# A change to a kernel

A Trainium2 kernel in raw Bass. Each change is traced through the code before it is run; then its result is given, and at the end why.

## The inputs

From the reference program:

~~~python
D_MODEL = 2048
BATCH = 1
SEQ = 256
DEPTH = 1
GRID_W = 64
MIX_WIDTH = D_MODEL
CONV_WIDTH = MIX_WIDTH // 2
NA_HEADS = 16
NA_HEAD_DIM = (MIX_WIDTH - CONV_WIDTH) // NA_HEADS
NA_WIDTH = NA_HEADS * NA_HEAD_DIM
CONV_KERNEL = 31
WIN_ROWS_MAX = 8
WIN_COLS = 16
D_FF = 4 * D_MODEL
IN_COLS = 2 * CONV_WIDTH + 3 * NA_WIDTH
RMS_EPS = 1e-6
LN_EPS = 1e-5
NEG_INF = -1e30
MLA_HEADS = 16
Q_LORA = 512
KV_LORA = 512
QK_NOPE = 128
QK_ROPE = 64
V_HEAD = 128
QK_HEAD = QK_NOPE + QK_ROPE
ROPE_THETA = 10000.0
Q_BLOCK = 128
SGU_WIDTH = D_MODEL
SGU_GROUPS = 8
SGU_GROUP_DIM = SGU_WIDTH // SGU_GROUPS
CHUNK = 128
PEER_HEADS = 8
N_KEYS = 128
N_EXPERTS = N_KEYS * N_KEYS
PEER_TOPK = 16
KEY_DIM = 128
TOKEN_BLOCK = 128
EPS = 1e-6
OFF_CQ = Q_LORA
OFF_CKV = OFF_CQ + KV_LORA
OFF_KPE = OFF_CKV + QK_ROPE
OFF_SGU = OFF_KPE + 2 * SGU_WIDTH
IN_COLS_2 = OFF_SGU + 2 * D_MODEL
_drawn_inputs = setup_inputs
def setup_inputs(seed=0):
    out = dict(first_inputs(seed))
    for name, value in second_inputs(seed + 1).items():
        if name != "x":
            out[name + "_2"] = value
    return out
def setup_inputs(seed=0):
    import zlib
    import numpy as np
    out = dict(_drawn_inputs(seed))
    spreads = {}
    factors = {'b_dw': 3.148,
     'conv_ln_b': 4.581,
     'rpb': 6.706,
     'g_norm1_2': 2.685,
     'g_q_a_2': 8.0,
     'g_kv_a_2': 5.564,
     'sgu_ln_g_2': 5.312,
     'sgu_ln_b_2': 26.381,
     'b_spatial_2': 3.853,
     'b_gate_2': 22.818,
     'g_norm2_2': 8.0}
    for name, (base, spread) in spreads.items():
        noise = np.random.default_rng([zlib.crc32(name.encode()), seed]).standard_normal(out[name].shape)
        drawn = base * np.exp(spread * noise) if base else spread * noise
        out[name] = __import__('jax').numpy.asarray(drawn.astype(out[name].dtype))
    for name, factor in factors.items():
        out[name] = (out[name] * factor).astype(out[name].dtype)
    return out
~~~

## The kernel

This version passes the check below. Parts that the changes do not touch are left out, as marked.

~~~python
from contextlib import ExitStack
import concourse.bass as bass
import numpy as np
from concourse import mybir
F32 = mybir.dt.float32
F32R = mybir.dt.float32r
I32 = mybir.dt.int32
U32 = mybir.dt.uint32
ACT = mybir.ActivationFunctionType
ALU = mybir.AluOpType
AX = mybir.AxisListType
P = 128
T = 256
NH = T // P
D = 2048
DC = D // P
CW = D // 2
CC = CW // P
TAPS = 31
PADT = T + TAPS - 1
HEADS, HD = 16, 64
GRID_W, WR, WC = 64, 8, 16
ROWS = T // GRID_W
FF = 4 * D
QUARTERS = FF // D
LORA, NOPE, ROPE, VH = 512, 128, 64, 128
QK = NOPE + ROPE
LC = LORA // P
GROUPS, GD = 8, 256
PH, NKEYS, TOPK = 8, 128, 16
PICKS = PH * TOPK
RING = 4
KPE_W = 256
GR = 8
NEG = -1e30
C_ID, C_NA, C_CAUSAL, C_TRIL, C_FREQ, C_IOTA = 0, 128, 384, 512, 640, 672
C_KEPT = 688
C_ALL = 800
VECS = [("pre_mix_g", DC), ("pre_mlp_g", DC), ("g_norm1_2", DC), ("g_norm2_2", DC), ("conv_ln_g", CC),
        ("conv_ln_b", CC), ("b_dw", CC), ("g_q_a_2", LC), ("g_kv_a_2", LC), ("b_spatial_2", GROUPS)]
VEC_AT = {}
_at = 0
for _name, _n in VECS:
    VEC_AT[_name] = _at
    _at += _n
VEC_ROWS = _at
# ... lines 47 to 52 left out
    window = np.where((key >= start) & (key < start + WC), 0.0, NEG)
# ... lines 54 to 56 left out
    half = ROPE // 2
# ... lines 58 to 72 left out
class Core:
    def __init__(self, nc, ctx):
        self.nc, self.stage = nc, 0
        self.past = []
        self.tiles = 0
        self.outs = 0
        self.ahead = 0
        self.paired = 0
        def sem(name):
            return ctx.enter_context(nc.semaphore(name))
        self.at = (nc.sbuf_base + 31) // 32 * 32
        sb = self.place
        self.const = sb("const", [P, C_KEPT])
        self.vec = sb("vec", [P, VEC_ROWS])
        self.small = sb("small", [P, 64])
        self.ring = sb("ring", [P, RING, 4, 512])
        self.wh = sb("wh", [P, 2, 4, 512], F32R)
        self.wl = sb("wl", [P, 2, 4, 512], F32R)
        self.x = sb("x", [P, NH, D])
        self.th = sb("th", [P, DC, T], F32R)
        self.tl = sb("tl", [P, DC, T], F32R)
        self.ps = ctx.enter_context(nc.psum_tensor("ps", [P, 8, 512], F32))
        self.landed = [sem(f"slab_landed{i}") for i in range(RING)]
        self.high_ready = sem("high_ready")
        self.low_ready = sem("low_ready")
        self.slabs_used = sem("slabs_used")
        self.outs_free = sem("outs_free")
        self.factor = self.small[:, 40:42]
        self.ident = self.const[:, C_ID:C_ID + P]
        self.arena = self.at
    def place(self, name, shape, dt=F32, at=None):
        at = self.at if at is None else self.arena + at
        size = 4 * int(np.prod(shape[1:]))
        self.at = at + (size + 31) // 32 * 32
        return self.nc.alloc_sbuf_tensor_at(name, shape, dt, offset=at)
    def scratch(self, at, *buffers):
        self.at = self.arena + at
        return [self.place(f"{b[0]}_{self.stage}", *b[1:]) for b in buffers]
    def v(self, name, chunk=0, n=1):
        return self.vec[:, VEC_AT[name] + chunk:VEC_AT[name] + chunk + n]
    def new(self, *names):
        self.stage += 1
        sems = [self.nc.alloc_semaphore(f"{n}_{self.stage}") for n in names]
        self.past += sems
        return sems
# ... lines 118 to 121 left out
            def _(pool):
                first = 0
                for n in range(1, len(ids) + 1):
                    if n == len(ids) or ids[n] != ids[n - 1] + 1:
                        pool.sem_clear(range(ids[first], ids[n - 1] + 1))
                        first = n
# ... lines 128 to 130 left out
    def load_slab(self, sp, dma, tile, i, first=False):
        if not first:
            sp.wait_ge(self.low_ready, (tile - 1) * (2 * RING) + (2 * i + 2))
        src = dma(i)
        if isinstance(src, tuple):
            for n in range(2):
                sp.dma_start(self.ring[:, i, :, n * T:(n + 1) * T], src[n]).then_inc(self.landed[i], 16)
            return
        sp.dma_start(self.ring[:, i, :, 0:src.shape[-1]], src).then_inc(self.landed[i], 16)
    def split_high(self, act, tile, i, w=512):
        act.wait_ge(self.landed[i], tile * 16 + (self.paired * 16 + 16))
        act.wait_ge(self.slabs_used, tile * RING + (i + 1))
        for two in (slice(0, 2), slice(2, 4)):
            self.nc.scalar.copy(self.wh[:, i % 2, two, 0:w], self.ring[:, i, two, 0:w]).then_inc(self.high_ready, 1)
    def split_low(self, dve, tile, i, w=512):
        for part, two in enumerate((slice(0, 2), slice(2, 4))):
            dve.wait_ge(self.high_ready, tile * (2 * RING) + (2 * i + part + 1))
            self.nc.vector.tensor_tensor(self.wl[:, i % 2, two, 0:w], self.ring[:, i, two, 0:w],
                                         self.wh[:, i % 2, two, 0:w].bitcast(F32), ALU.subtract).then_inc(self.low_ready, 1)
    def multiply_slab(self, pe, tile, i, out, th, tl, chunk, start, stop, w=512):
        mm = self.nc.tensor.matmul
# ... lines 152 to 163 left out
def tile_view(w, col, width=512):
    rows = w.rearrange("(s c p) n -> s p c n", c=4, p=P)
    def slab(i):
        return rows[i, :, :, bass.ds(col, width)]
    return slab
# ... lines 169 to 180 left out
def dense(core, name, n, source, evacuate, nexts, w=512, dve_slab=None, before=None,
          act_tile=None, dve_tile=None, act_slab=None, pool_part=None, after_slab=None, pe_slab=None, block=None, p0=0):
    nc, base, outs = core.nc, core.tiles, core.outs
    split = core.ahead
    core.ahead = 1 if nexts is not None else 0
# ... lines 186 to 192 left out
        block = block or local.enter_context(nc.Block())
# ... lines 194 to 263 left out
            def _(pool):
                pool_part(pool)
# ... lines 266 to 289 left out
def transpose_split(core, src, chunks, hi, lo, sems, scale=None):
    nc = core.nc
    turned, high, low = sems
    def psum(c):
        return core.ps[:, 4 + c % 4, 0:T]
    def pe_part(pe, first=0, end=chunks):
        for c in range(first, end):
            if c >= 4:
                pe.wait_ge(low, c - 3)
            for half in range(NH):
                last = nc.tensor.transpose(psum(c)[:, half * P:(half + 1) * P],
                                           src[:, half, c * P:(c + 1) * P], core.ident)
            last.then_inc(turned, 1)
    def act_part(act, first=0, end=chunks):
        for c in range(first, end):
            act.wait_ge(turned, c + 1)
            kw = {} if scale is None else {"scale": scale(c)}
            nc.scalar.activation(hi[:, c, :], psum(c), ACT.Copy, **kw).then_inc(high, 1)
    def dve_part(dve):
        for c in range(chunks):
            dve.wait_ge(high, c + 1)
            h = hi[:, c, :].bitcast(F32)
            if scale is None:
                nc.vector.tensor_tensor(lo[:, c, :], psum(c), h, ALU.subtract).then_inc(low, 1)
            else:
                nc.vector.scalar_tensor_tensor(out=lo[:, c, :], in0=psum(c), scalar=scale(c), in1=h,
                                               op0=ALU.mult, op1=ALU.subtract).then_inc(low, 1)
    return pe_part, act_part, dve_part
def rms_factor(nc, dve, step, ms, out, tmp, width, eps, mean_ready, rooted, k):
    nc.vector.tensor_scalar(ms, ms, 1.0 / width, eps, ALU.mult, ALU.add).then_inc(mean_ready, 1)
    dve.wait_ge(rooted, k)
    step(nc.vector.reciprocal(out, tmp))
    step(nc.vector.tensor_tensor(tmp, out, out, ALU.mult))
    step(nc.vector.tensor_tensor(tmp, tmp, ms, ALU.mult))
    step(nc.vector.tensor_scalar(tmp, tmp, -0.5, 1.5, ALU.mult, ALU.add))
    step(nc.vector.tensor_tensor(out, out, tmp, ALU.mult))
def newton_root(nc, step, ms, out, tmp):
    step(nc.vector.reciprocal(out, tmp))
    step(nc.vector.tensor_tensor(tmp, out, out, ALU.mult))
# ... lines 329 to 368 stand in the diff
    ms, rf, tmp, parts, parts_x = (core.small[:, a:b] for a, b in ((0, 2), (2, 4), (4, 6), (16, 24), (24, 32)))
    steps, mean_ready, rooted, x_ready, x_turned, x_high, x_low, x_sums = core.new(
        "dve_steps", "mean_ready", "rooted", "x_ready", "x_turned", "x_high", "x_low", "x_sums")
    parity = 0
    def bank(c):
        return core.ps[:, 4 + c % 4, 0:T]
# ... lines 375 to 380 left out
        def _(sp):
            for i in range(RING):
                core.load_slab(sp, nexts, base + 1, i)
    @block.tensor
    def _(pe):
        def turn(c):
            if c % 4 == 0:
                pe.wait_ge(x_ready, c // 2 + 2)
            if c >= 4:
                pe.wait_ge(x_low, c - 3)
            for half in range(NH):
                last = nc.tensor.transpose(bank(c)[:, half * P:(half + 1) * P], x[:, half, c * P:(c + 1) * P], core.ident)
            last.then_inc(x_turned, 1)
# ... lines 394 to 447 left out
    def _(dve):
        step = Steps(dve, steps)
# ... lines 450 to 457 left out
        def low(q):
# ... lines 459 to 463 left out
        for when in gained_when:
            dve.wait_ge(*when)
        mean(parts)
        dve.wait_ge(rooted, 1)
# ... lines 468 to 475 left out
        dve.wait_ge(x_sums, 2 * 4)
        mean(parts_x)
        dve.wait_ge(rooted, 2)
# ... lines 479 to 528 stand in the diff
        core.local = local
        pe_part, act_part, dve_part = transpose_split(core, src, chunks, hi, lo,
                                                      core.new("turned", "high", "low"), scale)
        block = local.enter_context(nc.Block())
# ... lines 533 to 535 left out
def mlp_stage(core, block, w_up, w_down, gain_row, gains, total, gained, nexts, scratch, junk):
    nc, base, outs = core.nc, core.tiles - 1, core.outs - 1
    parts = core.small[:, 16:24]
# ... lines 539 to 541 left out
    done, core.ahead, LAST = RING + core.ahead, 1, QUARTERS - 1
# ... lines 543 to 546 left out
    with ExitStack() as local:
        core.local = local
        cleared, squared, turned, f_high, f_low, gains_in, added, summed, scaled = core.new(
# ... lines 550 to 570 left out
            def turn(q, n):
                pe.wait_ge(squared, q * (2 * NT) + 2 * n + 2)
                pe.wait_ge(f_low, q * (2 * NT) + 2 * n + 2)
                for half in range(NH):
                    for j in range(4):
                        last = nc.tensor.transpose(core.ps[:, 4 + half, j * P:(j + 1) * P],
                                                   square[:, n % 2, half, j * P:(j + 1) * P], core.ident)
                    last.then_inc(turned, 1)
# ... lines 579 to 631 left out
        def _(pool):
            nc.gpsimd.memset(total[:], 0.0).then_inc(cleared, 1)
            with pool.Fori(0, QUARTERS) as q:
                for n in range(NT):
                    pool.wait_ge(core.outs_free, (q * (2 * NT) + (outs + n)) * 2 + 6)
                    for half in range(NH):
                        r = relu[:, n % 2, half, :]
                        nc.gpsimd.tensor_tensor(square[:, n % 2, half, :], r, r, ALU.mult).then_inc(squared, 1)
# ... lines 640 to 689 left out
def load_biases(sp, rpb, bias, biases_in, n):
    row, k = n // ROWS, n % ROWS
    half, r = row // (P // GRID_W), row % (P // GRID_W)
    src = bass.AP(rpb.tensor, (WR - 1 + k - row) * (2 * WC - 1) + WC - GRID_W,
# ... lines 694 to 708 left out
def mixing_source(w_in, w_out, s):
    t, r = mixing_slab(s)
    if t < PAIR_TILES:
        at = (0 if t < 4 else 2 * CW) + t % 4 * T
        return tile_view(w_in, at, T)(r), tile_view(w_in, at + CW, T)(r)
# ... lines 714 to 725 stand in the diff
        "conv_low", "stat_steps")
    (qk_turned, qk_laid, scored, masked, peaked, exps, inverted, evened, probs_turned, probs_laid, mixed, a_high, a_low) = core.new(
        "qk_turned", "qk_laid", "scored", "masked", "peaks_ready", "exps_ready", "inverted", "probs_even", "probs_turned",
        "probs_laid", "mixed", "attended_high", "attended_low")
    gains_in, summed, scaled = core.new("gain_rows_in", "squares_summed", "branch_scaled")
    biases_in = (upper_biases_in, lower_biases_in)
    parts = core.small[:, 16:24]
# ... lines 733 to 741 left out
    def bank(t, half):
        return core.ps[:, 2 * (t % 2) + half, :]
    def chunks(z, g):
        return z[:, 4 * g:4 * g + 4, :]
    def mix_bank(g):
# ... lines 747 to 752 stand in the diff
    @block.sync
    def _(sp):
# ... lines 755 to 760 stand in the diff
            if s < 2 * RING:
                some_biases(ROWS + 2 * (s - RING), 2)
            elif s < 3 * RING:
                some_biases(2 * ROWS + s - RING, 1)
            if s == IN_SLABS + RING:
                sp.wait_ge(silu, 2)
                sp.dma_start(b.gains[:], gain_row.partition_broadcast(P)).then_inc(gains_in, 16)
        for i in range(RING):
            core.load_slab(sp, nexts, base + MIX_TILES, i)
    @block.gpsimd
    def _(pool):
# ... lines 772 to 789 stand in the diff
            for c in range(2):
                for half in range(NH):
                    last = turn(core.ps[:, 4, c * T + half * P:c * T + (half + 1) * P],
                                b.raw[:, t % 2, half, T + c * P:T + (c + 1) * P], core.ident)
            last.then_inc(gated_turned, 1)
# ... lines 795 to 813 stand in the diff
            pe.wait_ge(probs_laid, h)
            for k in range(NH):
# ... lines 816 to 819 left out
        def weigh_values(g):
            pe.wait_ge(*evacuated(8 + g // 2))
            pe.wait_ge(probs_laid, 4 * g + 4)
# ... lines 823 to 829 stand in the diff
                pe.wait_ge(var_in, 1)
            for h in range(4 * g, 4 * g + 4):
                at, c = h % 2 * HD, h // 2 % 2
# ... lines 833 to 836 left out
        def sum_conv(p):
            pe.wait_ge(ones_in, 1)
            pe.wait_ge(taps, 2 * TAPS * (p + 1))
# ... lines 840 to 843 left out
        def sum_squares():
            for c in range(CC):
# ... lines 846 to 855 stand in the diff
            if s in (5, 9, 13, 17):
                turn_gated(s // RING - 1)
            if 23 <= s < 23 + HEADS:
# ... lines 859 to 866 left out
                sum_squares()
            if 38 <= s < 42:
# ... lines 869 to 876 stand in the diff
                    if t >= 2:
                        act.wait_ge(gated_turned, t - 1)
                    nc.scalar.activation(b.raw[:, t % 2, half, T:], bank(t, half)[:, T:], ACT.Sigmoid,
                                         scale=f).then_inc(gates_ready, 1)
                elif t < 8:
                    if t < 6:
                        act.wait_ge(gated_turned, t - 1)
                    else:
                        act.wait_ge(qk_turned, 2 * (t - 5))
                    nc.scalar.activation(b.raw[:, t % 2, half, :], bank(t, half), ACT.Copy, scale=f).then_inc(core.outs_free, 1)
                else:
                    nc.scalar.activation(b.v[:, half, (t - 8) * 512:(t - 7) * 512], bank(t, half), ACT.Copy,
                                         scale=f).then_inc(core.outs_free, 1)
        def lay_gated(t):
            act.wait_ge(gated_turned, t + 1)
            nc.scalar.copy(b.ut[:, 2 * t:2 * t + 2, side:side + T],
# ... lines 893 to 899 stand in the diff
        def exponents(h):
            act.wait_ge(peaked, h + 1)
            for half in range(NH):
                nc.scalar.activation(b.s[:, h % 2, half, :], b.s[:, h % 2, half, :], ACT.Exp,
                                     bias=b.peak[:, h % 2, half:half + 1],
                                     accum_out=b.total[:, h, half:half + 1]).then_inc(exps, 1)
        def squares_of_conv():
            for g in range(2):
                act.wait_ge(centred, g + 1)
                nc.scalar.activation(chunks(b.sq, g), chunks(b.xc, g), ACT.Square).then_inc(squared, 1)
        def sigmoids():
            for c in range(CC):
                act.wait_ge(normed, c // 4 + 1)
                nc.scalar.activation(b.raw_sq[:, c, :], b.xc[:, c, :], ACT.Sigmoid, scale=core.v("conv_ln_g", c),
                                     bias=core.v("conv_ln_b", c)).then_inc(sig, 1)
# ... lines 915 to 917 left out
        def attended_high(g):
            act.wait_ge(mixed, g + 1)
            nc.scalar.copy(core.th[:, CC + 2 * g:CC + 2 * g + 2, :], mix_bank(g)).then_inc(a_high, 1)
# ... lines 921 to 925 left out
        def sums(t):
            act.wait_ge(*used(t))
            if t > IN_TILES:
                act.wait_ge(core.outs_free, (t + outs) * 2 + 4)
            square(t, 1).then_inc(summed, 1)
            act.wait_ge(scaled, t - IN_TILES + 1)
# ... lines 932 to 939 stand in the diff
                lay_gated(s // RING - 1)
            if 22 <= s < 38 and s % RING in (2, 3):
# ... lines 942 to 946 left out
            if s == laid_at[-1] + 4:
                act.wait_ge(var_in, 1)
                nc.scalar.activation(ROOT, VAR, ACT.Sqrt).then_inc(rooted, 1)
# ... lines 950 to 962 left out
        nc.scalar.activation(core.small[:, 60:61], core.ident[:, 0:1], ACT.Sqrt)
        sums(MIX_TILES - 1)
# ... lines 965 to 970 stand in the diff
                o = b.raw[:, t % 2, half, T:]
                nc.vector.scalar_tensor_tensor(out=o, in0=bank(t, half)[:, 0:T], scalar=core.factor[:, half:half + 1], in1=o,
                                               op0=ALU.mult, op1=ALU.mult).then_inc(core.outs_free, 1)
        def some_taps(n0, n1):
            for n in range(n0, n1):
                c, k = work[n]
                if k == 0:
                    dve.wait_ge(pads, 2)
                    dve.wait_ge(gated_laid, c // 2 + 1)
                else:
                    dve.wait_ge(taps, n - 1)
# ... lines 982 to 986 left out
                                                          op0=ALU.mult, op1=ALU.add)
                ins_.then_inc(taps, 1)
# ... lines 989 to 995 stand in the diff
            o = b.s[:, h % 2].rearrange("p a (r k) -> p (a r) k", k=GRID_W)
            i = core.ps[:, 5, :].rearrange("p (r k) -> p r k", k=GRID_W)
            nc.vector.scalar_tensor_tensor(out=o, in0=i, scalar=scale, in1=m, op0=ALU.mult, op1=ALU.add).then_inc(masked, 1)
            dve.wait_ge(masked, h + 1)
            nc.vector.tensor_reduce(b.peak[:, h % 2, :], b.s[:, h % 2], AX.X, ALU.max, negate=True).then_inc(peaked, 1)
# ... lines 1001 to 1036 left out
        def conv_low(g):
            dve.wait_ge(c_high, g + 1)
            tt(chunks(core.tl, g), chunks(b.conv, g), chunks(core.th, g).bitcast(F32), ALU.subtract).then_inc(c_low, 1)
        def attended_low(g):
            dve.wait_ge(a_high, g + 1)
            c = slice(CC + 2 * g, CC + 2 * g + 2)
            tt(core.tl[:, c, :], mix_bank(g), core.th[:, c, :].bitcast(F32), ALU.subtract).then_inc(a_low, 1)
        def branch_scale(t):
            if t == IN_TILES:
                dve.wait_ge(gains_in, 16)
            dve.wait_ge(*used(t))
            tt(b.mix[:, 0, cols(t)], bank(t, 0), b.gains[:, cols(t)], ALU.mult).then_inc(scaled, 1)
# ... lines 1049 to 1056 stand in the diff
                variance()
            if 24 <= s < 24 + HEADS:
# ... lines 1059 to 1102 left out
    outs = core.outs
# ... lines 1104 to 1107 left out
    squares, = core.scratch(junk, ("junk", [P, 4, LORA]))
# ... lines 1109 to 1111 left out
    ms, rf, tmp = core.small[:, 0:4], core.small[:, 4:8], core.small[:, 8:12]
    freq = core.const[:, C_FREQ:C_FREQ + 32]
    def bank(c):
        return core.ps[:, 4 + c % 4, 0:T]
# ... lines 1116 to 1139 left out
    def by_vector(dve, slab, step=[]):
        if not step:
            step.append(Steps(dve, done))
        step = step[0]
# ... lines 1144 to 1206 left out
    nc, base, outs = core.nc, core.tiles, core.outs
    split, core.ahead = core.ahead, 1
# ... lines 1209 to 1212 left out
        def _(sp):
            for u in range(1, 4):
                for i in range(RING):
                    core.load_slab(sp, source(u), base + u, i)
            for i in range(RING):
                core.load_slab(sp, nexts, base + 4, i)
        @block.tensor
        def _(pe):
            for part in range(2):
                with pe.Fori(0, 2) as u:
                    for i in range(RING):
                        tile = u + (base + 2 * part)
                        pe.wait_ge(core.outs_free, u * 8 + (outs + 8 * part + i) * 2 + 2)
                        core.multiply_slab(pe, tile, i, 2 * (i % 2), ch, cl, LC * part, True, True, width(8 * part))
# ... lines 1227 to 1242 left out
        def _(dve):
            for s in range(split, 16):
                core.split_low(dve, base + s // RING, s % RING, width(s))
            core.split_low(dve, base + 4, 0)
# ... lines 1247 to 1250 left out
    outs = core.outs
    (turned, w_ready, sums, sums_dve, centred, mean_ready, rooted, done, scaled, normed, mixed, read) = core.new(
        "turned", "w_ready", "sums_by_act", "sums_by_dve", "centred", "mean_ready", "rooted", "dve_done",
        "scaled", "normed", "mixed", "read")
    wt, junk = core.scratch(scratch, ("w_spatial_t", [P, GROUPS, P]), ("junk", [P, D]))
    mean, ms, rf, tmp = (core.small[:, k:k + 2] for k in (12, 14, 16, 18))
# ... lines 1257 to 1291 left out
        for half in range(NH):
# ... lines 1293 to 1296 left out
    def by_vector(dve, slab, step=[]):
        if not step:
            step.append(Steps(dve, done))
        step = step[0]
# ... lines 1301 to 1340 left out
    nc, base, outs = core.nc, core.tiles, core.outs
    split, core.ahead = core.ahead, 1
    n, tiles = 2 * D // 512, D // 512
    slabs = n * RING
    steps, lead = HEADS + 3, 2
    scale = QK ** -0.5
# ... lines 1347 to 1349 left out
        core.local = local
# ... lines 1351 to 1360 left out
        block = local.enter_context(nc.Block())
# ... lines 1362 to 1463 left out
        def _(pool):
            nc.gpsimd.memset(masks[:, P:2 * P], 0.0).then_inc(masks_made, 1)
            for b in (0, 2):
                nc.gpsimd.tensor_copy(masks[:, b * P:(b + 1) * P], core.const[:, C_CAUSAL:C_CAUSAL + P]).then_inc(masks_made, 1)
# ... lines 1468 to 1535 left out
    half, h, v = u // PH, u % PH, core.nc.vector
# ... lines 1537 to 1564 left out
    step.all(v.scalar_tensor_tensor(out=b.expert_f[:], in0=b.keys_of[:, 0, where], scalar=float(NKEYS),
                                    in1=b.keys_of[:, 1, where], op0=ALU.mult, op1=ALU.add))
# ... lines 1567 to 1580 left out
    nc, base, outs = core.nc, core.tiles, core.outs
    split, core.ahead = core.ahead, 0
    x, W = core.x, 512
    ms, tmp, parts = core.small[:, 0:2], core.small[:, 4:6], core.small[:, 16:24]
# ... lines 1585 to 1589 left out
        core.local = local
# ... lines 1591 to 1600 left out
        def bank(c):
            return core.ps[:, 4 + c % 4, 0:T]
# ... lines 1603 to 1616 left out
            def turn_x(q):
                pe.wait_ge(core.outs_free, (q + outs) * 2 + 6)
                for c in range(4 * q, 4 * q + 4):
                    if q:
                        pe.wait_ge(x_low, c - 3)
                    for half in range(NH):
                        last = nc.tensor.transpose(bank(c)[:, half * P:(half + 1) * P], x[:, half, c * P:(c + 1) * P],
                                                   core.ident)
                    last.then_inc(x_turned, 1)
# ... lines 1626 to 1728 left out
        def _(pool):
            pool.wait_ge(p.picked, 1)
            for n in range(GR):
                if n < RING:
                    pool.wait_ge(core.low_ready, (base + 7) * (2 * RING) + (2 * n + 2))
                else:
                    pool.wait_ge(core.slabs_used, (base + 7) * RING + (RING + 1 + n % 2))
                gather_row(nc, p, n, peer_u)
# ... lines 1737 to 1781 left out
def peer_stage(core, block, p, peer_u, peer_v, counts, gain, out):
    nc = core.nc
    UNITS, KB, SLOTS, HALF = NH * PH, 1024, 6, D // 2
    v_rows = peer_v.rearrange("(a b) d -> a b d", a=NKEYS)
    v_pieces = peer_v.rearrange("e (c n) -> (e c) n", c=2)
    with ExitStack() as local:
        core.local = local
# ... lines 1789 to 1799 left out
        landed, rows = p.landed, p.rows
        place = core.place
# ... lines 1802 to 1819 left out
        ms, rf, tmp, sums_of = core.small[:, 0:2], core.small[:, 2:4], core.small[:, 4:6], core.small[:, 16:24]
# ... lines 1821 to 1982 left out
            def turn(half):
                pe.wait_ge(p.picked, (half + 1) * PH)
                if half:
                    pe.wait_ge(columns, 2)
                for n in range(2):
                    last = nc.tensor.transpose(core.ps[:, 6, n * P:(n + 1) * P], p.keys_of[:, n, half_of(half)], core.ident)
                last.then_inc(turned, 1)
                pe.wait_ge(weighted, half + 1)
                nc.tensor.transpose(core.ps[:, 6, 2 * P:3 * P], weight[:, half_of(half)], core.ident).then_inc(turned, 1)
# ... lines 1992 to 2043 left out
        def _(act):
# ... lines 2045 to 2123 left out
            for half in range(NH):
                act.wait_ge(piece_used, NH * PICKS - NH + half + 1)
                nc.scalar.activation(result[:, half, HALF:D], summed[:, half, :], ACT.Square,
                                     accum_out=sums_of[:, 4 * half + 2:4 * half + 3]).then_inc(sums, 1)
            for n in range(2 * NH):
# ... lines 2129 to 2131 left out
                nc.scalar.activation(result[:, half, c], left[:, half, c], ACT.Square,
                                     accum_out=sums_of[:, 4 * half + q:4 * half + q + 1]).then_inc(sums, 1)
# ... lines 2134 to 2136 left out
def build(nc, ins, out):
    with ExitStack() as ctx:
        core = Core(nc, ctx)
        KB = 1024
        place = core.place
        w_in, w_out, w_up, w_down = (ins[n][0] for n in ("w_in", "w_out", "w_up", "w_down"))
# ... lines 2143 to 2150 left out
        m.wdw_t = place("w_dw_turned", [P, CC, 32], at=25536)
        m.stat = place("stats", [P, 3, T], at=26560)
        m.ones = place("ones", [P, P], at=29632)
        m.peak = place("peaks", [P, 2, NH], at=30144)
# ... lines 2155 to 2169 stand in the diff
                                            scale=core.factor[:, half:half + 1])
# ... lines 2171 to 2177 stand in the diff
        mlp_gain = place("post_mlp_g_rows", [P, D], at=64 * KB)
        when = mlp_stage(core, block, w_up, w_down, ins["post_mlp_g"][0], mlp_gain, total, mlp, tile_view(w_in2, 0), 0, junk)
# ... lines 2180 to 2229 left out
        p.th = place("x_turned_high", [P, DC, T], F32R, at=0)
        p.tl = place("x_turned_low", [P, DC, T], F32R, at=16 * KB)
# ... lines 2232 to 2234 left out
        p.rows = place("expert_rows", [P, GR, D], at=-112 * KB)
# ... lines 2236 to 2243 left out
        p.squares = place("squares", [P, 2, 512], at=44 * KB)
# ... lines 2245 to 2248 left out
        block = ctx.enter_context(nc.Block())
# ... lines 2250 to 2264 left out
    arrays, ins = {}, {}
# ... lines 2266 to 2271 left out
        ins[name] = nc.dram_tensor(f"in_{name}", a.shape, _mybir.dt.from_np(a.dtype), kind="ExternalInput").ap()
    arrays["shape_constants"] = shape_constants()
    ins["shape_constants"] = nc.dram_tensor("shape_constants", (P, C_ALL), F32, kind="ExternalInput").ap()
# ... lines 2275 to 2280 left out
~~~

## The check

Each version is built for the chip and then run in the instruction-level simulator with its race detector on. The run must end, and the outputs must be finite and agree with the reference within bounds. A version can fail by a data race, a semaphore race, a deadlock, NaN or inf, wrong values, a read of memory that it has not written, or a refusal by the build. The simulator fills memory that was never written with NaN and refuses most reads of bytes that still belong to an earlier tile. The race detector takes semaphore waits and drains, with what follows from them, as order. Queue order serves between TensorE's matmuls and transposes, except in the row-tile case below; on another engine it does not order a compute instruction's write after an earlier compute instruction's read, whatever the distance. It also counts as data races, when nothing orders them, two engines on one PSUM bank and 32-partition quadrant, reads included; two matmuls from different row tiles of one tiling mode into one bank and quadrant; and two Pool instructions in which different Q7 cores both read or both write the same 16 partitions, the cores being counted from each operand's start partition. A wait on an engine's compute instruction covers its earlier compute instructions. Most reads of SBUF or PSUM bytes last written under another tensor's name are refused, padding included.

## Change 1, to the kernel above

~~~diff
--- before.py
+++ after.py
@@ -329,40 +329,6 @@
     step(nc.vector.tensor_tensor(tmp, tmp, ms, ALU.mult))
     step(nc.vector.tensor_scalar(tmp, tmp, -0.5, 1.5, ALU.mult, ALU.add))
     step(nc.vector.tensor_tensor(out, out, tmp, ALU.mult))
-def first_norm_stage(core, gain_name, scratch):
-    nc, x = core.nc, core.x
-    NQ, W = 4, D // 4
-    with ExitStack() as local:
-        core.local = local
-        done, mean_ready, rooted, x_sums, turned, high, low = core.new(
-            "dve_done", "mean_ready", "rooted", "x_sums", "turned", "high", "low")
-        squares, = core.scratch(scratch, ("square_junk", [P, D]))
-        ms, tmp, parts = core.small[:, 0:2], core.small[:, 4:6], core.small[:, 16:24]
-        pe_part, act_part, dve_part = transpose_split(core, x, DC, core.th, core.tl, (turned, high, low),
-                                                      lambda c: core.v(gain_name, c))
-        block = local.enter_context(nc.Block())
-        @block.scalar
-        def _(act):
-            for q in range(NQ):
-                act_part(act, 4 * q, 4 * q + 4)
-                for half in range(NH):
-                    n = NQ * half + q
-                    nc.scalar.activation(squares[:, (n % 4) * W:(n % 4 + 1) * W], x[:, half, q * W:(q + 1) * W], ACT.Square,
-                                         accum_out=parts[:, n:n + 1]).then_inc(x_sums, 1)
-                    if half == 0:
-                        act.wait_ge(x_sums, 2 * q + 1)
-            act.wait_ge(mean_ready, 1)
-            nc.scalar.activation(tmp, ms, ACT.Sqrt).then_inc(rooted, 1)
-        @block.vector
-        def _(dve):
-            step = Steps(dve, done)
-            dve_part(dve)
-            dve.wait_ge(x_sums, 2 * NQ)
-            step(nc.vector.tensor_reduce(ms, parts.rearrange("p (h q) -> p h q", h=NH), AX.X, ALU.add))
-            rms_factor(nc, dve, step, ms, core.factor, tmp, D, 1e-6, mean_ready, rooted, 1)
-        @block.tensor
-        def _(pe):
-            pe_part(pe)
 def residual_tile_stage(core, block, gained, gained_when, eps, gain_name, junk, nexts=None, evacuate=None, next_w=512):
     nc, base, outs, x = core.nc, core.tiles, core.outs, core.x
     core.ahead = 1
@@ -479,50 +445,6 @@
         newton_root(nc, step, ms, core.factor, tmp)
     core.tiles += 1
     core.outs += 1
-def setup_stage(core, ins, first, turned_taps):
-    nc = core.nc
-    with ExitStack() as local:
-        core.local = local
-        const_in, rows_in, taps_in, x_in, turned, copied = core.new(
-            "const_in", "rows_in", "taps_in", "x_in", "turned", "copied")
-        rows, taps = core.scratch(0, ("vec_rows", [VEC_ROWS, P]), ("taps_rows", [TAPS, CW]))
-        block = local.enter_context(nc.Block())
-        @block.sync
-        def _(sp):
-            sp.dma_start(core.const[:], ins["shape_constants"][:, 0:C_KEPT]).then_inc(const_in, 16)
-            sp.dma_start(core.x[:], ins["x"][0].rearrange("(h p) d -> p h d", p=P)).then_inc(x_in, 16)
-            sp.wait_ge(x_in, 16)
-            sp.wait_ge(rows_in, 16 * len(VECS))
-            for i in range(RING):
-                core.load_slab(sp, first, 0, i, first=True)
-        @block.tensor
-        def _(pe):
-            pe.wait_ge(const_in, 16)
-            pe.wait_ge(rows_in, 16 * len(VECS))
-            nc.tensor.transpose(core.ps[:, 0, 0:VEC_ROWS], rows[:], core.ident[0:VEC_ROWS, 0:VEC_ROWS]).then_inc(turned, 1)
-            pe.wait_ge(taps_in, 16)
-            for c in range(CC):
-                last = nc.tensor.transpose(core.ps[:, 1, c * 32:c * 32 + TAPS], taps[:, c * P:(c + 1) * P],
-                                           core.ident[0:TAPS, 0:TAPS])
-            last.then_inc(turned, 1)
-        @block.scalar
-        def _(act):
-            for name, n in VECS:
-                at = VEC_AT[name]
-                src = ins[name][0]
-                if len(src.shape) == 1:
-                    src = src.rearrange("(c p) -> c p", p=P)
-                act.dma_start(rows[at:at + n, :], src).then_inc(rows_in, 16)
-            act.dma_start(taps[:], ins["w_dw"][0]).then_inc(taps_in, 16)
-        @block.vector
-        def _(dve):
-            nc.vector.memset(core.small[:, 0:1], 0.0).then_inc(core.slabs_used, 2)
-            nc.vector.memset(core.small[:, 1:2], 0.0).then_inc(core.outs_free, 4)
-            dve.wait_ge(turned, 1)
-            nc.vector.tensor_copy(core.vec[:], core.ps[:, 0, 0:VEC_ROWS]).then_inc(copied, 1)
-            dve.wait_ge(turned, 2)
-            nc.vector.tensor_copy(turned_taps[:, :, 0:TAPS],
-                                  core.ps[:, 1, 0:CC * 32].rearrange("p (c k) -> p c k", k=32)[:, :, 0:TAPS]).then_inc(copied, 1)
 def split_stage(core, src, chunks, hi, lo, scale=None):
     nc = core.nc
     with ExitStack() as local:
@@ -714,12 +636,18 @@
     if t < IN_TILES:
         return tile_view(w_in, 4 * CW + (t - 8) * 512)(r)
     return tile_view(w_out, (t - IN_TILES) * 512)(r)
-def mixing_stage(core, block, w_in, w_out, rpb, gain_row, nexts, b):
-    nc, base, outs = core.nc, core.tiles, core.outs
-    split, core.ahead = core.ahead, 1
+def mixing_stage(core, block, ins, nexts, b):
+    nc, base, outs, x = core.nc, core.tiles, core.outs, core.x
+    w_in, w_out, rpb, gain_row = (ins[n][0] for n in ("w_in", "w_out", "rpb", "post_mix_g"))
+    core.ahead = 1
+    const_in, rows_in, taps_in, x_in, rows_turned, rows_copied, taps_turned, taps_copied = core.new(
+        "const_in", "rows_in", "taps_in", "x_in", "rows_turned", "rows_copied", "taps_turned", "taps_copied")
+    x_turned, x_high, x_low, x_sums, mean_ready, x_rooted, factored = core.new(
+        "x_turned", "x_high", "x_low", "x_sums", "mean_ready", "x_rooted", "factor_steps")
+    ms, tmp, x_parts = core.small[:, 0:2], core.small[:, 4:6], core.small[:, 24:32]
     scale, side = HD ** -0.5, (TAPS - 1) // 2
-    (upper_biases_in, lower_biases_in, biases_masked, gates_ready, pads, ones_in, gated_turned, gated_laid, taps) = core.new(
-        "upper_biases_in", "lower_biases_in", "biases_masked", "gates_ready", "pads", "ones_in", "gated_turned", "gated_laid",
+    (upper_biases_in, lower_biases_in, windows_made, gates_ready, pads, ones_in, gated_turned, gated_laid, taps) = core.new(
+        "upper_biases_in", "lower_biases_in", "windows_made", "gates_ready", "pads", "ones_in", "gated_turned", "gated_laid",
         "taps_done")
     (mean, centred, squared, var, var_in, rooted, normed, sig, affine, silu, c_high, c_low, stat_steps) = core.new(
         "mean", "centred", "squared", "var", "var_in", "rooted", "normed", "sigmoid", "affine", "silu_ready", "conv_high",
@@ -747,6 +675,10 @@
         return core.ps[:, MIX_BANKS[g], :].rearrange("p (c t) -> p c t", c=2)
     def cols(t):
         return slice((t - IN_TILES) * 512, (t - IN_TILES + 1) * 512)
+    def x_bank(c):
+        return core.ps[:, 4 + c % 4, 0:T]
+    def x_gain(c):
+        return core.v("pre_mix_g", c)
     def head_biases(h):
         m = b.bias[:, h]
         return bass.AP(m.tensor, m.offset + GRID_W - 1, [list(m.ap[0]), [GRID_W, NH * ROWS], [-1, GRID_W]])
@@ -755,6 +687,12 @@
         def some_biases(n0, n):
             for k in range(n0, n0 + n):
                 load_biases(sp, rpb, b.bias, biases_in, k)
+        sp.dma_start(core.const[:], ins["shape_constants"][:, 0:C_KEPT]).then_inc(const_in, 16)
+        sp.dma_start(x[:], ins["x"][0].rearrange("(h p) d -> p h d", p=P)).then_inc(x_in, 16)
+        sp.wait_ge(x_in, 16)
+        sp.wait_ge(rows_in, 16 * len(VECS))
+        for s in range(RING):
+            core.load_slab(sp, lambda i: mixing_source(w_in, w_out, s), 0, s, first=True)
         some_biases(0, ROWS)
         for s in range(RING, MIX_SLABS):
             core.load_slab(sp, lambda i: mixing_source(w_in, w_out, s), base + s // RING, s % RING)
@@ -772,18 +710,50 @@
         nc.gpsimd.memset(b.ut[:, :, 0:side], 0.0).then_inc(pads, 1)
         nc.gpsimd.memset(b.ut[:, :, side + T:], 0.0).then_inc(pads, 1)
         nc.gpsimd.memset(b.ones[:], 1.0 / CW).then_inc(ones_in, 1)
-        window = core.const[:, C_NA:C_NA + T].unsqueeze(1).broadcast_to([P, 2, T])
-        for half in range(NH):
-            pool.wait_ge(biases_in[half], 16 * ROWS * NH)
-            for h in range(0, HEADS, 2):
-                pool.wait_ge(core.slabs_used, (6 + 4 * half + h // 4) + 3)
-                nc.gpsimd.tensor_tensor(b.bias[:, h:h + 2, half, :], b.bias[:, h:h + 2, half, :], window,
-                                        ALU.add).then_inc(biases_masked, 1)
-        pool.wait_ge(biases_masked, HEADS)
+        pool.wait_ge(const_in, 16)
+        pool.wait_ge(pads, 2)
+        pool.wait_ge(ones_in, 1)
+        step = Steps(pool, windows_made)
+        for odd in range(2):
+            o = slice((1 - odd) * HD, (2 - odd) * HD)
+            mine = core.const[o, C_ID + (1 - odd) * GRID_W:C_ID + (2 - odd) * GRID_W]
+            reach = core.const[o, C_NA:C_NA + T]
+            reach = bass.AP(reach.tensor, reach.offset + GRID_W - 1, [list(reach.ap[0]), [GRID_W, ROWS], [-1, GRID_W]])
+            for n in range(2):
+                z = b.qk[o, n, odd]
+                step(nc.gpsimd.tensor_copy(z[:, 0].rearrange("p (r k) -> p r k", k=GRID_W),
+                                           mine.unsqueeze(1).broadcast_to([HD, ROWS, GRID_W])))
+                step(nc.gpsimd.tensor_copy(z[:, 1].rearrange("p (r k) -> p r k", k=GRID_W), reach))
         pool.wait_ge(mixed, len(MIX_BANKS))
     @block.tensor
     def _(pe):
         mm, turn = nc.tensor.matmul, nc.tensor.transpose
+        def turn_x(q):
+            for c in range(4 * q, 4 * q + 4):
+                if c >= 4:
+                    pe.wait_ge(x_low, c - 3)
+                for half in range(NH):
+                    last = turn(x_bank(c)[:, half * P:(half + 1) * P], x[:, half, c * P:(c + 1) * P], core.ident)
+                last.then_inc(x_turned, 1)
+        def turn_taps():
+            pe.wait_ge(taps_in, 16)
+            for c in range(CC):
+                last = turn(core.ps[:, 2, c * 32:c * 32 + TAPS], b.taps_rows[:, c * P:(c + 1) * P], core.ident[0:TAPS, 0:TAPS])
+            last.then_inc(taps_turned, 1)
+        def first_slab(i):
+            for k in range(4):
+                pe.wait_ge(x_low, 4 * i + k + 1)
+                if k % 2 == 0:
+                    pe.wait_ge(core.low_ready, 2 * i + k // 2 + 1)
+                for half in range(NH):
+                    hi, lo = (z[:, 4 * i + k, half * P:(half + 1) * P] for z in (core.th, core.tl))
+                    wh, wl = core.wh[:, i % 2, k], core.wl[:, i % 2, k]
+                    mm(bank(0, half), hi, wh, start=i == 0 and k == 0, stop=False)
+                    mm(bank(0, half), hi, wl, start=False, stop=False)
+                    last = mm(bank(0, half), lo, wh, start=False, stop=i == RING - 1 and k == 3)
+                if k == 1 and i < 3:
+                    turn_x(i + 1)
+            last.then_inc(core.slabs_used, 1)
         def turn_gated(t):
             pe.wait_ge(*evacuated(t))
             pe.wait_ge(gated_laid, t)
@@ -795,19 +765,20 @@
         def turn_heads(u):
             pe.wait_ge(*evacuated(4 + u // 2))
             pe.wait_ge(gated_laid, 4)
-            pe.wait_ge(qk_laid, u)
+            pe.wait_ge(qk_laid, 2 * u)
             for c in range(2):
                 for half in range(NH):
                     last = turn(core.ps[:, 4, c * T + half * P:c * T + (half + 1) * P],
                                 b.raw[:, u // 2 % 2, half, c * T + u % 2 * P:c * T + (u % 2 + 1) * P], core.ident)
             last.then_inc(qk_turned, 1)
         def score(h):
-            at = h % 2 * HD
-            pe.wait_ge(qk_laid, h // 2 + 1)
+            z = b.qk[:, h // 2 % 2, h % 2]
+            pe.wait_ge(windows_made, 8)
+            pe.wait_ge(qk_laid, h + 1)
             pe.wait_ge(masked, h)
             for half in range(NH):
-                last = mm(core.ps[:, 5, half * T:(half + 1) * T], b.qk[at:at + HD, h // 2, 0, half * P:(half + 1) * P],
-                          b.qk[at:at + HD, h // 2, 1, :], start=True, stop=True)
+                last = mm(core.ps[:, 5, half * T:(half + 1) * T], z[:, 0, half * P:(half + 1) * P], z[:, 1, :],
+                          start=True, stop=True)
             last.then_inc(scored, 1)
         def turn_probs(h):
             pe.wait_ge(evened, h + 1)
@@ -823,7 +794,7 @@
             if g == 0:
                 pe.wait_ge(masked, HEADS)
             elif g == 1:
-                pe.wait_ge(qk_laid, HEADS // 2)
+                pe.wait_ge(qk_laid, HEADS)
             elif g == 2:
                 pe.wait_ge(probs_laid, HEADS)
             else:
@@ -846,10 +817,22 @@
                 pe.wait_ge(squared, c // 4 + 1)
                 last = mm(core.ps[:, 7, T:2 * T], b.ones[:], b.sq[:, c, :], start=c == 0, stop=c == CC - 1)
             last.then_inc(var, 1)
+        pe.wait_ge(const_in, 16)
+        pe.wait_ge(rows_in, 16 * len(VECS))
+        turn(core.ps[:, 0, 0:VEC_ROWS], b.vec_rows[:], core.ident[0:VEC_ROWS, 0:VEC_ROWS]).then_inc(rows_turned, 1)
+        pe.wait_ge(x_in, 16)
+        turn_x(0)
         for s in range(MIX_SLABS):
             t, r = mixing_slab(s)
             if r == 0:
                 pe.wait_ge(core.outs_free, (t + outs) * 2 + 2)
+            if s < RING:
+                first_slab(s)
+                if s == 1:
+                    turn_taps()
+                continue
+            if s == RING:
+                pe.wait_ge(taps_copied, 1)
             if t >= IN_TILES:
                 pe.wait_ge(*((c_low, r + 1) if r < 2 else (a_low, 2 * (r - 1))))
             core.multiply_slab(pe, base + s // RING, s % RING, 2 * (t % 2), core.th, core.tl, 4 * r, r == 0, r == RING - 1)
@@ -869,8 +852,30 @@
                 weigh_values(s - 38)
     @block.scalar
     def _(act):
+        def x_high_part(q):
+            act.wait_ge(rows_copied, 1)
+            for c in range(4 * q, 4 * q + 4):
+                act.wait_ge(x_turned, c + 1)
+                nc.scalar.activation(core.th[:, c, :], x_bank(c), ACT.Copy, scale=x_gain(c)).then_inc(x_high, 1)
+        def x_squares(q):
+            for half in range(NH):
+                n = NH * q + half
+                if n >= 2:
+                    act.wait_ge(x_sums, n - 1)
+                nc.scalar.activation(b.x_squares[:, n % 2, :], x[:, half, q * 512:(q + 1) * 512], ACT.Square,
+                                     accum_out=x_parts[:, 4 * half + q:4 * half + q + 1]).then_inc(x_sums, 1)
+        for name, n in VECS:
+            at = VEC_AT[name]
+            src = ins[name][0]
+            if len(src.shape) == 1:
+                src = src.rearrange("(c p) -> c p", p=P)
+            act.dma_start(b.vec_rows[at:at + n, :], src).then_inc(rows_in, 16)
+        act.dma_start(b.taps_rows[:], ins["w_dw"][0]).then_inc(taps_in, 16)
+        act.wait_ge(x_in, 16)
         def read_out(t):
             act.wait_ge(*used(t))
+            if t == 0:
+                act.wait_ge(factored, 6)
             for half in range(NH):
                 f = core.factor[:, half:half + 1]
                 if t < 4:
@@ -893,7 +898,11 @@
                            core.ps[:, 4, :].rearrange("p (c t) -> p c t", c=2)).then_inc(gated_laid, 1)
         def lay_heads(u):
             act.wait_ge(qk_turned, u + 1)
-            nc.scalar.copy(b.qk[:, u, :, :], core.ps[:, 4, :].rearrange("p (c t) -> p c t", c=2)).then_inc(qk_laid, 1)
+            if u >= 2:
+                act.wait_ge(scored, 2 * (u - 1))
+            for odd in range(2):
+                o = slice(odd * HD, (odd + 1) * HD)
+                nc.scalar.copy(b.qk[o, u % 2, odd], core.ps[o, 4, :].rearrange("p (c t) -> p c t", c=2)).then_inc(qk_laid, 1)
         def lay_probs(h):
             act.wait_ge(probs_turned, h + 1)
             nc.scalar.copy(b.bias[:, h, :, :], core.ps[:, 6, :].rearrange("p (k t) -> p k t", k=2)).then_inc(probs_laid, 1)
@@ -932,8 +941,19 @@
             square(t, 0).then_inc(core.outs_free, 1)
         for s in range(MIX_SLABS):
             core.paired = min(s // RING + 1, PAIR_TILES)
-            if s >= split:
-                core.split_high(act, base + s // RING, s % RING)
+            if s in (0, 2, 3):
+                x_high_part(max(s - 1, 0))
+            core.split_high(act, base + s // RING, s % RING)
+            if s == 2:
+                x_squares(0)
+            if s == 3:
+                x_high_part(3)
+                x_squares(1)
+            if s == RING:
+                x_squares(2)
+                x_squares(3)
+                act.wait_ge(mean_ready, 1)
+                nc.scalar.activation(tmp, ms, ACT.Sqrt).then_inc(x_rooted, 1)
             if s % RING == 0 and 0 < s <= IN_SLABS:
                 read_out(s // RING - 1)
             if s in (7, 11, 15, 19):
@@ -965,6 +985,27 @@
     @block.vector
     def _(dve):
         tt = nc.vector.tensor_tensor
+        def x_low_part(q):
+            for c in range(4 * q, 4 * q + 4):
+                dve.wait_ge(x_high, c + 1)
+                nc.vector.scalar_tensor_tensor(out=core.tl[:, c, :], in0=x_bank(c), scalar=x_gain(c),
+                                               in1=core.th[:, c, :].bitcast(F32), op0=ALU.mult,
+                                               op1=ALU.subtract).then_inc(x_low, 1)
+        def copy_taps():
+            dve.wait_ge(taps_turned, 1)
+            nc.vector.tensor_copy(b.wdw_t[:, :, 0:TAPS],
+                                  core.ps[:, 2, 0:CC * 32].rearrange("p (c k) -> p c k", k=32)[:, :, 0:TAPS]).then_inc(taps_copied, 1)
+        def x_factor():
+            step = Steps(dve, factored)
+            dve.wait_ge(x_sums, 2 * 4)
+            step(nc.vector.tensor_reduce(ms, x_parts.rearrange("p (h q) -> p h q", h=NH), AX.X, ALU.add))
+            nc.vector.tensor_scalar(ms, ms, 1.0 / D, 1e-6, ALU.mult, ALU.add).then_inc(mean_ready, 1)
+            dve.wait_ge(x_rooted, 1)
+            newton_root(nc, step, ms, core.factor, tmp)
+        nc.vector.memset(core.small[:, 8:9], 0.0).then_inc(core.slabs_used, 2)
+        nc.vector.memset(core.small[:, 9:10], 0.0).then_inc(core.outs_free, 4)
+        dve.wait_ge(rows_turned, 1)
+        nc.vector.tensor_copy(core.vec[:], core.ps[:, 0, 0:VEC_ROWS]).then_inc(rows_copied, 1)
         def gate(t):
             for half in range(NH):
                 dve.wait_ge(gates_ready, 2 * t + half + 1)
@@ -989,7 +1030,8 @@
         def mask_and_peak(h):
             dve.wait_ge(scored, h + 1)
             if h == 0:
-                dve.wait_ge(biases_masked, HEADS)
+                for half in range(NH):
+                    dve.wait_ge(biases_in[half], 16 * ROWS * NH)
             if h >= 2:
                 dve.wait_ge(probs_turned, h - 1)
             m = head_biases(h)
@@ -1049,8 +1091,14 @@
             dve.wait_ge(summed, t - IN_TILES + 1)
             tt(b.mix[:, 1, cols(t)], bank(t, 1), b.gains[:, cols(t)], ALU.mult).then_inc(core.outs_free, 1)
         for s in range(MIX_SLABS):
-            if s >= split:
-                core.split_low(dve, base + s // RING, s % RING)
+            if s in (0, 2, 3):
+                x_low_part(max(s - 1, 0))
+            core.split_low(dve, base + s // RING, s % RING)
+            if s == 3:
+                x_low_part(3)
+                copy_taps()
+            if s == RING:
+                x_factor()
             if s in (5, 9, 13, 17):
                 gate(s // RING - 1)
             if s == laid_at[-1] + 4:
@@ -2155,15 +2203,16 @@
         m.total = place("totals", [P, HEADS, NH], at=30176)
         m.inverse = place("inverses", [P, HEADS, NH], at=30304)
         m.s = place("scores", [P, 2, NH, T], at=30720)
-        m.qk = place("heads_turned", [P, HEADS // 2, 2, T], at=34816)
+        m.qk = place("heads_turned", [P, 2, 2, 2, T], at=34816)
         m.v = place("values", [P, NH, CW], at=51200)
         m.sq = place("squares", [P, CC, T], at=51200)
         m.bias = place("biases", [P, HEADS, NH, T], at=61728)
         m.mix = place("mix_gained", [P, NH, D], at=0)
         m.gains = place("post_mix_g_rows", [P, D], at=16384)
         m.junk = junk = place("square_junk", [P, NH, 512], at=80 * KB)
-        setup_stage(core, ins, lambda i: mixing_source(w_in, w_out, i), m.wdw_t)
-        first_norm_stage(core, "pre_mix_g", 16 * KB)
+        m.vec_rows = place("vec_rows", [VEC_ROWS, P], at=8192)
+        m.taps_rows = place("taps_rows", [TAPS, CW], at=8192 + 512)
+        m.x_squares = place("x_squares", [P, 2, 512], at=51200)
         def scale_to(dst, func=ACT.Copy):
             def evacuate(act, t, half, psum):
                 return nc.scalar.activation(dst[:, half, bass.ds(t * 512, psum.shape[-1])], psum, func,
@@ -2171,7 +2220,7 @@
             return evacuate
         block_1 = ExitStack()
         block = block_1.enter_context(nc.Block())
-        when = mixing_stage(core, block, w_in, w_out, ins["rpb"][0], ins["post_mix_g"][0], tile_view(w_up, 0), m)
+        when = mixing_stage(core, block, ins, tile_view(w_up, 0), m)
         residual_tile_stage(core, block, m.mix, (when,), 1e-6, "pre_mlp_g", junk)
         total = place("mlp", [P, NH, D], at=48 * KB)
         mlp = place("mlp_gained", [P, NH, D], at=32 * KB)
~~~

### Trace

1. Hunks in order.
- `first_norm_stage` and `setup_stage` are removed, with their blocks and the barriers between them.
- `mixing_stage` takes `ins`, drops `split` and creates 15 new semaphores. `biases_masked` becomes `windows_made`.
- SP: loads const, x and the first four ring slabs.
- Pool: no longer adds windows to `b.bias`. It writes one-hot and window rows into `b.qk`.
- PE: rows turn (bank 0), taps turn (bank 2), x turns (banks 4-7), and `first_slab` into banks 0 and 1. `score` now contracts 128 partitions.
- ACT: vector-row DMAs, `x_high_part`, `x_squares`, Sqrt, `lay_heads` in two copies.
- DVE: seed memsets, vec copy, `x_low_part`, `copy_taps`, `x_factor`; it waits on `biases_in` directly.
- Placement: `qk` becomes [P,2,2,2,T], 8192 bytes; `vec_rows`, `taps_rows` and `x_squares` are new.

2. Start of the block. SP waits `x_in` 16 and `rows_in` 160, from ten DMAs that ACT issues before any wait. PE waits `const_in` and `rows_in`, then turns 104 rows into bank 0. DVE waits `rows_turned`, copies `core.vec`, and increments `rows_copied`. ACT's first use of `core.v` follows `act.wait_ge(rows_copied, 1)`. DVE reads `x_gain(c)` after its own vec write, and queue order would not make that safe on the Vector engine (the Trainium skill, VectorE page). `dve.wait_ge(x_high, c + 1)` closes it, because x_high comes after ACT's wait on rows_copied.

3. Bank 0 reuse. Does `first_slab(0)` write bank 0 while DVE reads the rows? Its first wait is `x_low` 1, incremented by a DVE instruction after the vec copy, so the read is covered.

4. Seeds. DVE adds 2 to `slabs_used` and 4 to `outs_free`. Could a PE increment meet ACT's first wait, `slabs_used` >= 1? PE's first increment needs x_low, hence needs the DVE memset first. The single source is certain. `outs_free` demands 2 at t=0, 4 at t=1 and 6 at t=2; later increments depend on the earlier work. The memsets write small columns 8 and 9, apart from ms 0:2, tmp 4:6 and x_parts 24:32.

5. The first four slabs, run by hand.
- PE: `turn_x(0)` gives x_turned 4. ACT s=0: highs 0-3, split 0. DVE s=0: lows 0-3, split low 0. PE slab 0 needs x_low 1..4 and low_ready 1, 2; after k=1 `turn_x(1)` needs x_low 1..4. slabs_used becomes 3.
- ACT s=1 needs slabs_used 2, already there. ACT s=2: highs 4-7, then split 2 needs slabs_used 3. DVE follows the same order. PE slab 1 needs x_low 5..8 and low_ready 3, 4, then turns chunks 8-11 and the taps.
- ACT s=3: highs 8-11, split 3 needs slabs_used 4 (slab 1 done), then highs 12-15, whose turns sit in PE slab 2 and need x_low 9..12. DVE does lows 8-11, split low 3, lows 12-15. PE slab 3 needs x_low 16 and low_ready 8.
No cycle appears.

6. PSUM banks in that phase. Chunk c reuses bank 4+c%4 after `x_low` c-3, which covers the ACT read too, since DVE waits for x_high. Turns share no bank with the open sums in 0 and 1, so a `first_mm` clear cannot reach them (the Trainium skill, PSUM page). Before bank 4 is used at s=5, PE has waited x_low 16. Taps use bank 2; tile 1 waits `taps_copied` 1. Column 31 of each group is neither written nor read.

7. Factor. `x_squares` n waits x_sums n-1 before reusing slot n%2, which is the completion of n-2. n runs 0..7, and `x_factor` waits 8. Steps: one reduction plus five in `newton_root` give 6, equal to `act.wait_ge(factored, 6)`. ACT at s=4 performs split_high(4), the squares, the wait on mean_ready and Sqrt; DVE does split_low(4) first, which only needs that high split. It progresses. Whether `Steps` waits after each instruction is in lines left out; its other uses rely on that.

8. Window rows. For odd=0, data sits in partitions 0-63 and Pool fills 64-127: `mine` is the identity block [64:128, 64:128], repeated over 4 rows, so partition 64+c is 1 at column c. `reach` undoes the reversed storage with offset +63 and step -1, as `head_biases` does. The product adds window(column, key), 0 or -1e30; times 0.125 it is -1.25e29, still far below any score. A zero times -1e30 is zero, so no NaN. The old code used one window for both halves, so its partition depends on column alone, p%64.

9. Pool cores. Copies starting at partition 64 use a different core numbering from 128-partition memsets. `pads` 2 and `ones_in` 1 are waited for first, and every copy goes through `step`. The count is 2*2*2 = 8, matching `windows_made` 8. Source and destination have equal start partitions; all is SBUF.

10. `b.qk` slots. Head h needs `qk_laid` h+1: u=h//2 gives 2u+odd+1, equal. `lay_heads(u)` overwrites slot u-2 after `scored` 2(u-1), which covers heads 2u-4 and 2u-3. ACT writes only the data half, so windows persist. `turn_heads` waits 2u; the last consumer waits 16, the total.

11. Does the new `scored` wait deadlock? `lay_heads(2)` at s=26 needs score(1) at s=22; u=3 at s=27 needs score(3) at s=24; u=7 at s=35 needs score(11) at s=32, which needs masked 11, DVE s=33, and probs_turned 9. That needs exponents(8) from ACT. Its slab is in left-out lines, but weigh_values(3) at s=41 needs probs_laid 16, consistent with a lag putting head 8 by s=34. The chain appears to progress, less certainly than the rest.

12. Biases. DVE now waits both halves at 16*4*2 = 128, eight DMAs each. `lay_probs(h)` overwrites bias h after mask h has read it, through the scored and peaked chain.

13. Memory. vec_rows spans 8192-8704, taps_rows 8704-12800, x_squares 51200-55296. The last precedes values, first written by read_out(8); ACT waited mean_ready in between. Buffers at 0-25536 are placed in left-out lines; raw takes 8192 bytes, and ut and conv would fit the rest. Conv begins after gated_laid, behind PE's reads of both row tensors. qk is written earlier than before, but no printed neighbour overlaps 34816-43008. wdw_t is read after gated_laid, behind PE's `taps_copied` wait.

14. Weighing. No printed line yields a fault. The riskiest new access is the reuse of a qk slot with persistent window halves, closed by `act.wait_ge(scored, 2 * (u - 1))`; the residual risk is the slab offsets of exponents and unseen placements. The forecast is a pass.

Verdict before the run: it passes the check (chance of passing: 86 in 100).

### Result

The version passed the check. It also gave the right result on a Trainium2 chip.

## Why change 1 passed

A near version read memory that it had not written, or went out of bounds:

~~~text
RuntimeError: Attempt to read data for sbuf tensor const_49 (id: 6) accessed memory that's uninitialized
~~~

From that version to this one:

~~~diff
--- before.py
+++ after.py
@@ -711,4 +711,5 @@
         nc.gpsimd.memset(b.ut[:, :, side + T:], 0.0).then_inc(pads, 1)
         nc.gpsimd.memset(b.ones[:], 1.0 / CW).then_inc(ones_in, 1)
+        pool.wait_ge(const_in, 16)
         pool.wait_ge(pads, 2)
         pool.wait_ge(ones_in, 1)
~~~

The place that could most easily have broken is Pool's first read of `core.const`. Before the change, `setup_stage` loaded the constants in an earlier block, in which PE waited `const_in` 16, so they had landed before the mixing block. That stage is now gone: SP issues `sp.dma_start(core.const[:], ...).then_inc(const_in, 16)` in the same block in which Pool builds the window rows from `core.const[o, C_ID ...]` and `core.const[o, C_NA:C_NA + T]`.

Pool's other two waits, `pads` 2 and `ones_in` 1, count its own memsets and say nothing about SP's DMA. Only `pool.wait_ge(const_in, 16)` orders the read after the load. 16 is the full count of one DMA, which the Trainium skill's DMA page gives as the only value that means all data landed.

The near version differs in that line alone and stopped with "sbuf tensor const_49 ... accessed memory that's uninitialized". The message names the tensor, not the reader. The only line that differs is a wait of Pool, and PE has its own `const_in` wait, so the reader is a Pool copy. The first one, from `mine`, already reads `core.const`. The deciding rule comes from the code and the message: within one block, each engine that reads a DMA's destination needs an order after its completion.

The trace in hindsight. Steps 2 to 6 closed the start-up order, PSUM reuse and seeds, step 9 the count of `windows_made` (8), and step 10 the slot reuse (16 `qk_laid` increments). The deciding line was missed: step 2 gives PE's wait on `const_in`, while step 9 lists Pool's waits as `pads` 2 and `ones_in` 1 and never closes Pool's read of the freshly loaded constants. Step 14 ranks the slot reuse as riskiest instead. Step 7 leaned on the unseen body of `Steps`, step 11 on unseen slab offsets of `exponents`, and step 13 on unseen placements; the result settles those doubts for this version.

To carry over. When a separate load stage is folded into the block that uses its data, list every engine that reads each loaded buffer and find, for each one, a wait that follows from the DMA's full count; waits on that engine's own memsets do not serve.
